# A change to a kernel

A Trainium2 kernel in raw Bass for eight cores. Each change is traced through the code before it is run; then its result is given, and at the end why.

## The inputs

From the reference program:

~~~python
D_MODEL = 1024
BATCH = 4
SEQ = 8192
DEPTH = 1
ATT_HEADS = 8
ATT_KV_HEADS = 2
ATT_HEAD_DIM = 64
WINDOW = 128
ATT_BLOCK = 128
RET_HEADS = 4
RET_QK_DIM = 64
RET_V_DIM = 128
RET_CHUNK = 128
ROT_BASE = 10000.0
ATT_WIDTH = ATT_HEADS * ATT_HEAD_DIM
ATT_KV_WIDTH = ATT_KV_HEADS * ATT_HEAD_DIM
RET_QK_WIDTH = RET_HEADS * RET_QK_DIM
RET_WIDTH = RET_HEADS * RET_V_DIM
MIX_WIDTH = ATT_WIDTH + RET_WIDTH
IN_SPLITS = (ATT_WIDTH, ATT_KV_WIDTH, ATT_KV_WIDTH, ATT_WIDTH,
             RET_QK_WIDTH, RET_QK_WIDTH, RET_WIDTH, RET_WIDTH)
IN_WIDTH = sum(IN_SPLITS)
RMS_EPS = 1e-6
GN_EPS = 1e-6
NEG_INF = -1e30
kernel_name = "hymba_swa_sink_retention_hybrid"
def setup_inputs(seed: int = 0) -> dict:
    key = jax.random.key(seed)
    ks = jax.random.split(key, 8)
    x = jax.random.normal(ks[0], (BATCH, SEQ, D_MODEL), jnp.float32)
    norm_g = 1.0 + 0.02 * jax.random.normal(ks[1], (DEPTH, D_MODEL), jnp.float32)
    w_in = jax.random.normal(ks[2], (DEPTH, D_MODEL, IN_WIDTH), jnp.float32) * D_MODEL ** -0.5
    att_sinks = 0.5 * jax.random.normal(ks[3], (DEPTH, ATT_HEADS), jnp.float32)
    ret_gn_g = 1.0 + 0.02 * jax.random.normal(ks[4], (DEPTH, RET_WIDTH), jnp.float32)
    w_out = jax.random.normal(ks[5], (DEPTH, MIX_WIDTH, D_MODEL), jnp.float32) * MIX_WIDTH ** -0.5
    final_g = 1.0 + 0.02 * jax.random.normal(ks[6], (D_MODEL,), jnp.float32)
    return {"x": x, "norm_g": norm_g, "w_in": w_in, "att_sinks": att_sinks,
            "ret_gn_g": ret_gn_g, "w_out": w_out, "final_g": final_g}
~~~

## The kernel

This version passes the check below. Parts that the changes do not touch are left out, as marked.

~~~python
import math
from contextlib import ExitStack
import numpy as np
import ml_dtypes
import concourse.bass as bass
import concourse.mybir as mybir
from concourse.bass_utils import run_bass_kernel_spmd
F32 = mybir.dt.float32
BF16 = mybir.dt.bfloat16
AF = mybir.ActivationFunctionType
ALU = mybir.AluOpType
AX = mybir.AxisListType
D = 1024
NCORES = 8
SEQ = 8192
HALF = SEQ // 2
CH = 128
RMS_EPS = 1e-6
GN_EPS = 1e-6
NEG = -30000.0
ATT_SCALE = 64 ** -0.5
A_RV, A_AK, A_AV, A_AQ = 0, 512, 640, 768
B_AZ, B_RZ, B_RQ, B_RK = 0, 512, 1024, 1280
WA = 1280
WB = 1536
WP = 1280
NX = 7
NTB = 5
NST = 3
NKV = 4
LAG = 2
PIECES = [(0, 0), (1, 0), (0, 1), (2, 0), (3, 0), (1, 1), (4, 0), (5, 0), (2, 1), (6, 0), (7, 0), (3, 1), (4, 1), (5, 1),
          (6, 1), (7, 1)]
NHD = 3
DE = D + 8
SEMS = (
# ... lines 37 to 49 left out
    def __init__(self, e):
        self.e = e
        self.level = {}
    def wait_ge(self, sem, n):
        if n > self.level.get(sem.name, 0):
            self.e.wait_ge(sem, n)
            self.level[sem.name] = n
def build_program(NP, NM):
    NT = NP + NM
    nc = bass.Bass("TRN2", target_bir_lowering=False)
    es = ExitStack()
    def dram(name, shape, dt, kind="ExternalInput"):
        return nc.dram_tensor(name, list(shape), dt, kind=kind).ap()
# ... lines 63 to 80 left out
    def sb(name, shape, dt):
        return es.enter_context(nc.sbuf_tensor(name, list(shape), dt))
    def slots(name, n, shape, dt):
        return [sb(f"{name}{i}", shape, dt) for i in range(n)]
# ... lines 85 to 118 left out
    rotw = sb("rotw0", [128, 512], F32)
    qkp = slots("qkp", 2, [128, 512], BF16)
    qT = slots("qT", 2, [128, 2, 128], BF16)
    kTp = slots("kTp", 2, [128, 2, 2, 128], BF16)
    rv = slots("rv", 3, [128, 512], BF16)
    gate_all = sb("gate", [128, 2048], F32)
    gate = [gate_all[:, i * 1024:(i + 1) * 1024] for i in range(2)]
    dkt = sb("dkt", [128, NP * 4], F32)
    dkr = sb("dkr", [128, 4 * 8], F32)
    ssq = sb("ssq", [128, 8], F32)
    rr = sb("rr", [128, 8], F32)
    PT = [[sb(f"PT{i}_{u}", [128, 1024], BF16) for u in range(2)] for i in range(2)]
    qk_pre = [PT[1][i // 2][:, (i % 2) * 512:(i % 2 + 1) * 512] for i in range(4)]
    sqq = sb("sqq0", [128, 512], BF16)
    sqk = sb("sqk0", [128, 128], BF16)
    Mq = slots("Mq", 2, [128, 2], F32)
    Mk = slots("Mk", 3, [128, 2], F32)
    tmpc = slots("tmpc", 2, [128, 8], F32)
    negC = slots("negC", 2, [128, 2], F32)
    osq = sb("osq0", [128, 4, 132], F32)
    esk = slots("esk", 2, [128, 8], F32)
    scD = slots("scD", 2, [128, 512], BF16)
    Sst = sb("Sst", [128, 2, 128], F32)
    Sdec = sb("Sdec", [128, 2, 128], F32)
    Sbf = slots("Sbfp", 2, [128, 2, 2, 128], BF16)
    den = slots("den", 2, [128, 16], F32)
    gns = slots("gns", 2, [128, 12], F32)
    gg = sb("gg0", [128, 512], F32)
    mix = slots("mix", 2, [128, D], BF16)
    mixT = slots("mixT", 2, [128, D], BF16)
    yy = slots("yy", 2, [128, DE], F32)
    stat2 = slots("stat2", 2, [128, 4], F32)
    ring = PT[0] + [mixT[0]] + hm + mix + [mixT[1]]
    NHS = len(ring)
    ring = [ring[(i - NP) % NHS] for i in range(NHS)]
    Gbf, GT = yy[0][:, 0:D].bitcast(BF16), yy[1][:, 0:D].bitcast(BF16)
    def hh(c):
        return ring[c % NHS]
    def r_col(c):
        return rst[:, c % 8:c % 8 + 1]
    ps = es.enter_context(nc.psum_tensor("ps", [128, 8 * 512], F32))
    bank = [ps[:, i * 512:(i + 1) * 512] for i in range(8)]
    RING = (0, 1, 2, 7)
    def ring_bank(k):
        return bank[RING[k % 4]]
    def pairs(m):
        return (3, 5) if m % 2 == 0 else (5, 3)
    def two(b):
        return ps[:, b * 512:(b + 2) * 512]
    s = {n: es.enter_context(nc.semaphore(n)) for n in SEMS}
    block = es.enter_context(nc.Block())
    def tbx(c):
        return (4, 0, 1, 2, 3)[(c - NP) % NTB]
    def hte_dve(c):
        return c < 6 or c % 3 != 2
    def n_hte(c, dve):
        return sum(1 for i in range(c + 1) if hte_dve(i) == dve)
    def piece_after(c):
        return 2 + (c - 5) // 5 * 2 + (c % 5 == 3) if c >= 5 and c % 5 in (1, 3) else None
    def piece_of(n):
        return PIECES[n - 2]
    def piece_at(i):
        return piece_after(i + LAG) if i + LAG < NP + 2 else None
    def values_at(i):
        n = piece_at(i)
        return piece_of(n)[0] if n is not None and piece_of(n)[1] == 0 else None
    def wait_rows(w, c):
        w.wait_ge(s["hh_d"], min(c + 1, NHD))
        if c >= NHD:
            w.wait_ge(s["hh_p"], c + 1 - NHD)
    def w_piece(n):
        return wstage[n % NST], s[f"ws{n % NST}"], 16 * (n // NST + 1)
    def sp_program(e):
        w = Passed(e)
        def load_x(c):
            if c >= NX:
                if c - NX < NP:
                    wait_rows(w, c - NX)
                    w.wait_ge(s["sqx"], c - NX + 1)
                else:
                    w.wait_ge(s["yy1"], c - NX - NP + 1)
            e.dma_start(out=xs[c % NX][:, 0:D], in_=x_d[c * CH:(c + 1) * CH, :]).then_inc(s[f"xl{c % NX}"], 16)
        def load_w(n):
            st, q, _ = w_piece(n)
            if n >= NST:
                free_stage(n - NST)
            if n < 2:
                e.dma_start(out=st[:, 0:1024], in_=wk_d[:, n * 1024:(n + 1) * 1024]).then_inc(q, 16)
            elif n < 18:
                kb, part = piece_of(n)
                e.dma_start(out=st[:, :], in_=wr_d[kb * 128:(kb + 1) * 128, part * WP:(part + 1) * WP]).then_inc(q, 16)
            else:
                kb = n - 18
                e.dma_start(out=st[:, 0:D], in_=wo_d[kb * 128:(kb + 1) * 128, :]).then_inc(q, 16)
        def free_stage(n):
            if n < 2:
                w.wait_ge(s["wk"], 4 * (n + 1))
            elif n < 18:
                kb, part = piece_of(n)
                if part == 0:
                    w.wait_ge(s["wv"], kb + 1)
                    w.wait_ge(s["wa"], kb + 1)
                else:
                    w.wait_ge(s["wb"], kb + 1)
            else:
                w.wait_ge(s["wo"], n - 18 + 1)
        def load_tb(c):
            if c < NP + NTB:
                if c > NP:
                    w.wait_ge(s["rotw"], NP // 2 - 4 + c - NP)
            else:
                w.wait_ge(s["rotw"], NP // 2 + c - NTB - NP + 1)
            e.dma_start(out=tb[tbx(c)], in_=tab_d[(c - NP) * CH:(c - NP + 1) * CH, :]).then_inc(s[f"tl{tbx(c)}"], 16)
        def load_cs(i):
            e.dma_start(out=gate_all[:, i * 512:(i + 1) * 512], in_=cs_d[:, i * 512:(i + 1) * 512]).then_inc(s[f"cs{i}"], 16)
        def load_xT(c):
            m = c - NP
            if m >= 2:
                w.wait_ge(s["hTc"], m - 1)
            elif m == 1:
                w.wait_ge(s["g"], NP - NHS + 1 + max(i for i in range(NHS) if ring[(NP - NHS + i) % NHS] in hm))
            e.dma_start(out=xT[m % 2], in_=xT_d[m * CH:(m + 1) * CH, :]).then_inc(s[f"xt{m % 2}"], 16)
        def store_r(c):
            n = c - NP + 1
            w.wait_ge(s["rstd"], n + 1)
            e.dma_start(out=r_d[n:n + 1, :].rearrange("o t -> t o"), in_=r_col(c)).then_inc(s[f"rs{n % 2}"], 16)
        def load_r(c):
            n = c - NP + 1
            w.wait_ge(s[f"rs{n % 2}"], 16 * (n // 2 + 1))
            if n >= 3:
                w.wait_ge(s["kT"], (n - 2))
            e.dma_start(out=Rb[n % 3][:, :], in_=r_d[n:n + 1, :].partition_broadcast(128)).then_inc(s[f"rl{n % 3}"], 16)
        load_x(0)
        e.dma_start(out=ident_bf[:, :], in_=idb_d[:, :]).then_inc(s["ident"], 16)
        e.dma_start(out=g_col[:, :], in_=g_d[:, :]).then_inc(s["gcol"], 16)
        load_w(0)
        load_w(1)
        load_x(1)
        e.dma_start(out=dkt[:, :], in_=dk_d[:, :]).then_inc(s["dkt"], 16)
        load_cs(0)
        for c in range(2, NP + 2):
            load_x(c)
            if piece_after(c) is not None:
                load_w(piece_after(c))
            if c in (7, 14, 21):
                load_cs(c // 7)
            if c == 10:
                e.dma_start(out=gn_col[:, 0:4], in_=gn_d[:, :]).then_inc(s["late0"], 16)
                e.dma_start(out=sinks[:, :], in_=snk_d[:, :]).then_inc(s["late1"], 16)
            if c == NP - 3:
                load_xT(NP)
        store_r(NP - 1)
        load_r(NP - 1)
        store_r(NP)
        load_r(NP)
        load_w(14)
        load_tb(NP)
        load_w(15)
        load_xT(NP + 1)
        load_w(16)
        store_r(NP + 1)
        load_w(17)
        for i, (t, d) in ((2, (cdtab, cd_d)), (3, (masks, msk_d)), (4, (causal, cz_d))):
            e.dma_start(out=t[:, :], in_=d[:, :]).then_inc(s[f"late{i}"], 16)
        load_r(NP + 1)
        load_x(NP + 2)
        load_tb(NP + 1)
        load_xT(NP + 2)
        load_w(18)
        load_x(NP + 3)
        load_tb(NP + 2)
        load_w(19)
        e.dma_start(out=fg_rep[:, :], in_=fg_d[:, :]).then_inc(s["late5"], 16)
        store_r(NP + 2)
        load_r(NP + 2)
        for n in range(20, 26):
            load_w(n)
        def store(m):
            w.wait_ge(s["fin"], m + 1)
            e.dma_start(out=out_d[m * CH:(m + 1) * CH, :], in_=yy[m % 2][:, 0:D]).then_inc(s[f"st{m % 2}"], 16)
        for t in range(NM):
            if t + 4 < NM:
                load_x(NP + t + 4)
            if t + 3 < NM:
                load_xT(NP + t + 3)
                load_tb(NP + t + 3)
                store_r(NP + t + 3)
            if t >= 3:
                store(t - 3)
            if t + 3 < NM:
                load_r(NP + t + 3)
        store(NM - 3)
        store(NM - 2)
        for h in range(2):
            w.wait_ge(s["fin"], NM + h)
            e.dma_start(out=out_d[(NM - 1) * CH:NM * CH, h * 512:(h + 1) * 512],
                        in_=yy[(NM - 1) % 2][:, h * 512:(h + 1) * 512]).then_inc(s[f"sl{h}"], 16)
        n0 = (NM - 1 + 1) // 2
        e.wait_ge(s["st0"], 16 * n0)
        e.wait_ge(s["st1"], 16 * (NM - 1 - n0))
        e.wait_ge(s["sl0"], 16)
        e.wait_ge(s["sl1"], 16)
    def pe_program(e):
        w = Passed(e)
        def rows_of(c):
            if c < NP:
                w.wait_ge(s["hTe_d"], n_hte(c, True))
                w.wait_ge(s["hTe_a"], n_hte(c, False))
            else:
                w.wait_ge(s["hTc"], c - NP + 1)
        def by_token(out, W, w0, n, c):
            for kb in range(8):
                last = e.matmul(out, lhsT=hT[c % 2][:, kb * 128:(kb + 1) * 128], rhs=W[:, kb, w0:w0 + n],
                                start=(kb == 0), stop=(kb == 7))
            return last
        def by_feature(out, W, w0, c):
            for kb in range(8):
                last = e.matmul(out, lhsT=W[:, kb, w0:w0 + 128], rhs=hT[c % 2][:, kb * 128:(kb + 1) * 128],
                                start=(kb == 0), stop=(kb == 7))
            return last
        def transposes(c):
            wait_rows(w, c)
            if c >= 2:
                w.wait_ge(s["hTe_d"], n_hte(c - 2, True))
                w.wait_ge(s["hTe_a"], n_hte(c - 2, False))
            if c == 0:
                w.wait_ge(s["ident"], 16)
            pb = bank[c % 2].bitcast(BF16)
            for kb in range(8):
                last = e.transpose(pb[:, kb * 128:(kb + 1) * 128], hh(c)[:, kb * 128:(kb + 1) * 128], ident_bf[:])
            last.then_inc(s["tp"], 1)
        def prefix_keys(c):
            b = bank[RING[2 + (c // 2) % 2]]
            rows_of(c)
            if c == 0:
                w.wait_ge(s["wk"], 8)
            if c % 2 == 0 and c >= 4:
                w.wait_ge(s["rotw"], c // 2 - 1)
            by_token(b[:, (c % 2) * 256:(c % 2 + 1) * 256], Wb, B_RK, 256, c).then_inc(s["kp"], 1)
        def prefix_state(c):
            w.wait_ge(s["qkb"], c // 2 + 1)
            for j in range(2):
                for half in range(2):
                    last = e.matmul(bank[3 + j * 2 + half],
                                    lhsT=qk_pre[(c // 2) % 4][:, (c % 2) * 256 + j * 128:(c % 2) * 256 + (j + 1) * 128],
                                    rhs=hh(c)[:, half * 512:(half + 1) * 512], start=(c == 0), stop=(c == NP - 1))
            last.then_inc(s["g"], 1)
        def key_value(c, b, done):
            by_feature(b[:, 0:128], Wa, A_AK, c)
            by_token(b[:, 128:256], Wa, A_AV, 128, c).then_inc(done, 1)
        for i in range(NP):
            if i >= 5:
                prefix_state(i - 5)
            transposes(i)
            if i >= 1:
                prefix_keys(i - 1)
        prefix_state(NP - 5)
        prefix_keys(NP - 1)
        w.wait_ge(s["wa"], 8)
        w.wait_ge(s["rotw"], NP // 2 - 1)
        key_value(NP - 1, bank[2], s["akav_p"])
        prefix_state(NP - 4)
        def project(j):
            c = NP + j
            b = ring_bank(0)
            rows_of(c)
            if j >= 1:
                w.wait_ge(s["grz"], j)
            else:
                w.wait_ge(s["hTe_d"], n_hte(NP - 2, True))
                w.wait_ge(s["hTe_a"], n_hte(NP - 2, False))
            for q in range(4):
                last = by_feature(b[:, q * 128:(q + 1) * 128], Wa, A_AQ + q * 128, c)
            last.then_inc(s["aq"], 1)
            if j == 0:
                w.wait_ge(s["sqk"], 1)
                w.wait_ge(s["rotw"], NP // 2)
                e.matmul(bank[7][:, 0:128], lhsT=ones_bf[:], rhs=sqk[:], start=True, stop=True).then_inc(s["nkp"], 1)
            else:
                w.wait_ge(s["qkTe"], 3 * j)
            key_value(c, ring_bank(1), s["akav"])
            if j > 0:
                queries_keys(j)
            if j == 0:
                w.wait_ge(s["Mk"], 1)
                w.wait_ge(s["wv"], 8)
            elif j <= 3:
                w.wait_ge(s["gaz"], j)
            else:
                w.wait_ge(s["yy1"], j - 3)
            by_token(ring_bank(3), Wa, A_RV, 512, c).then_inc(s["rvp"], 1)
            w.wait_ge(s["sqq"], j + 1)
            e.matmul(ring_bank(4)[:, 0:512], lhsT=ones_bf[:], rhs=sqq[:], start=True, stop=True).then_inc(s["nq"], 1)
            w.wait_ge(s["va"], j + 2)
            w.wait_ge(s["sqk"], j + 2)
            e.matmul(ring_bank(5)[:, 0:128], lhsT=ones_bf[:], rhs=sqk[:], start=True, stop=True).then_inc(s["nk"], 1)
        def queries_keys(j):
            if j == 0:
                w.wait_ge(s["kT"], 1)
                w.wait_ge(s["va"], 1)
                w.wait_ge(s["wb"], 8)
            elif j <= 2:
                w.wait_ge(s["rotw"], NP // 2 + j)
            elif j == 3:
                w.wait_ge(s["mixTe"], 1)
            else:
                w.wait_ge(s["yy0"], j - 3)
            by_token(ring_bank(2), Wb, B_RQ, 512, NP + j).then_inc(s["rqrk"], 1)
        def gates(j):
            c = NP + j
            w.wait_ge(s["rv"], j + 1)
            by_token(ring_bank(7), Wb, B_AZ, 512, c).then_inc(s["az"], 1)
            w.wait_ge(s["Mq"], j + 1)
            by_token(ring_bank(8), Wb, B_RZ, 512, c).then_inc(s["rz"], 1)
        def mix_transposes(m, b):
            w.wait_ge(s["mixr"], m + 1)
            w.wait_ge(s["rotw"], NP // 2 + min(m + 3, NM))
            if m == NM - 2:
                w.wait_ge(s["yy0"], m - 1)
            pb = b.bitcast(BF16)
            for kb in range(8):
                last = e.transpose(pb[:, kb * 128:(kb + 1) * 128], mix[m % 2][:, kb * 128:(kb + 1) * 128], ident_bf[:])
            last.then_inc(s["mt"], 1)
        def last_transposes(part, b):
            if part == 0:
                w.wait_ge(s["mixa"], NM)
                w.wait_ge(s["exp0"], NM)
            else:
                w.wait_ge(s["mixr"], NM)
                w.wait_ge(s["yy1"], NM - 2)
            pb = b.bitcast(BF16)
            for kb in range(4 * part, 4 * part + 4):
                last = e.transpose(pb[:, kb * 128:(kb + 1) * 128], mix[(NM - 1) % 2][:, kb * 128:(kb + 1) * 128], ident_bf[:])
            last.then_inc(s["mt"], 1)
        def query_key_transposes(j):
            p = ring_bank(9).bitcast(BF16)
            w.wait_ge(s["qkb"], NP // 2 + j + 1)
            w.wait_ge(s["Mk"], j + 2)
            for i in range(4):
                last = e.transpose(p[:, i * 128:(i + 1) * 128], qkp[j % 2][:, i * 128:(i + 1) * 128], ident_bf[:])
            last.then_inc(s["qkt"], 1)
        def scores(m):
            x, y = pairs(m)
            w.wait_ge(s["aqT"], m + 1)
            for blk, first in ((0, x), (1, y)):
                slot = (NP + m - 1 + blk) % NKV
                if blk == 0:
                    if m == 0:
                        w.wait_ge(s["gte_d"], 1)
                        w.wait_ge(s["gte_a"], 1)
                        w.wait_ge(s["late3"], 16)
                    else:
                        w.wait_ge(s["mixa"], m)
                else:
                    w.wait_ge(s["kT"], m + 2)
                    if m == 0:
                        w.wait_ge(s["s0"], 2)
                    else:
                        w.wait_ge(s["gg"], m)
                        w.wait_ge(s["sst"], 2 * m)
                masked = m == 0 and blk == 0
                for g in range(2):
                    if masked:
                        e.matmul(bank[first + g], lhsT=ident_bf[:], rhs=masks[:], start=True, stop=False)
                for g in range(2):
                    h = slice(g * 64, (g + 1) * 64)
                    last = e.matmul(bank[first + g], lhsT=kTa[slot][h, :], rhs=aqT[m % 2][h, :], start=not masked, stop=True)
                last.then_inc(s["sc0"] if blk == 0 else s["sc1"], 1)
        def retention_scores(m):
            b = bank[pairs(m)[0]]
            w.wait_ge(s["qkTe"], 3 * (m + 1))
            w.wait_ge(s["exp0"], m + 1)
            for j in range(2):
                for r in range(2):
                    q = r * 2 + j
                    last = e.matmul(b[:, q * 128:(q + 1) * 128], lhsT=kTp[m % 2][:, r, j, :], rhs=qT[m % 2][:, j, :],
                                    start=True, stop=True)
            last.then_inc(s["scT"], 1)
        def values(m):
            pair = two(pairs(m)[1])
            w.wait_ge(s["sel"], 2 * m + 1)
            w.wait_ge(s["va"], m + 2)
            for g in range(2):
                for j in range(4):
                    for blk in range(2):
                        last = e.matmul(pair[:, g * 512 + j * 65:g * 512 + (j + 1) * 65],
                                        lhsT=PT[m % 2][blk][:, g * 512 + j * 128:g * 512 + (j + 1) * 128],
                                        rhs=Vaug[(NP + m - 1 + blk) % NKV][:, g, :], start=(blk == 0), stop=(blk == 1))
            last.then_inc(s["pv"], 1)
        def retention_out(m):
            b = bank[pairs(m)[0]]
            w.wait_ge(s["scD"], m + 1)
            w.wait_ge(s["sbf"], 2 * (m + 1))
            for j in range(2):
                both = b.rearrange("p (r j e) -> p j r e", r=2, j=2)[:, j]
                e.matmul(both, lhsT=qT[m % 2][:, j, :], rhs=Sbf[m % 2][:, j, :, :], start=True, stop=False, skip_group_check=True)
                for r in range(2):
                    q = r * 2 + j
                    last = e.matmul(b[:, q * 128:(q + 1) * 128], lhsT=scD[m % 2][:, q * 128:(q + 1) * 128],
                                    rhs=rv[m % 3][:, q * 128:(q + 1) * 128], start=False, stop=True, skip_group_check=True)
            last.then_inc(s["orr"], 1)
        def state(m):
            b = bank[pairs(m)[0] + 1]
            for j in range(2):
                last = e.matmul(b[:, j * 256:(j + 1) * 256], lhsT=qkp[m % 2][:, (2 + j) * 128:(3 + j) * 128],
                                rhs=rv[m % 3][:].rearrange("p (r j e) -> p j r e", r=2, j=2)[:, j], start=True, stop=True)
            last.then_inc(s["kv"], 1)
# ... lines 526 to 546 left out
        def first_state_transposes():
            for j in range(2):
                w.wait_ge(s["gbf_a"], 2)
                w.wait_ge(s["gbf_d"], 2)
                pb = bank[3 + j].bitcast(BF16)
                for kb in range(8):
                    last = e.transpose(pb[:, kb * 128:(kb + 1) * 128],
                                       Gbf[:, j * 1024 + kb * 128:j * 1024 + (kb + 1) * 128], ident_bf[:])
                last.then_inc(s["gt"], 1)
        def first_state():
            for j in range(2):
                w.wait_ge(s["gte_d"] if j == 0 else s["gte_a"], 1)
                for kb in range(8):
                    last = e.matmul(bank[5][:, j * 256:(j + 1) * 256],
                                    lhsT=GT[:, j * 1024 + kb * 128:j * 1024 + (kb + 1) * 128],
                                    rhs=Wa[:, kb, A_RV:A_RV + 512].rearrange("p (r j e) -> p j r e", r=2, j=2)[:, j],
                                    start=(kb == 0), stop=(kb == 7))
            last.then_inc(s["gf"], 1)
# ... lines 565 to 584 left out
            retention_out(t)
            query_key_transposes(t + 1)
            if t >= 2:
                output(t - 2, out_banks)
        m = NM - 1
        scores(m)
        retention_scores(m)
        mix_transposes(m - 1, ring_bank(6))
        output(m - 2, (ring_bank(0), ring_bank(1)))
        values(m)
        retention_out(m)
        output(m - 1, out_banks)
        x, y = pairs(m)
        last_transposes(0, bank[x + 1])
        last_transposes(1, ring_bank(1))
        output(m, (bank[y], bank[y + 1]), 0, 4)
        output(m, (bank[y], bank[y + 1]), 4, 8)
    def act_program(e):
        w = Passed(e)
        def square_x(c):
            sx = c % NX
            w.wait_ge(s[f"xl{sx}"], 16 * (c // NX + 1))
            if c == 0:
                w.wait_ge(s["ebias"], 1)
            if 8 <= c < NP + 8:
                w.wait_ge(s["rr"], (c - 8) // 2 + 1)
            if c >= NP + 7:
                w.wait_ge(s["rstd"], c - 6 - NP)
            if c >= 1:
                w.wait_ge(s["sqx"], c)
            if c >= NP + 6:
                w.wait_ge(s["sqy"], c - NP - 5)
            e.activation(out=junk[:, 0:D + 1], in_=xs[sx][:, 0:D + 1], func=AF.Square,
                         accum_out=ssq[:, c % 8:c % 8 + 1]).then_inc(s["sqx"], 1)
        def evict_rows(c):
            w.wait_ge(s["tp"], c + 1)
            if c >= 2:
                w.wait_ge(s["kp"], c - 1)
            e.activation(out=hT[c % 2][:], in_=bank[c % 2].bitcast(BF16)[:, 0:1024], func=AF.Copy).then_inc(s["hTe_a"], 1)
        def cast_keys(n):
            st, q, v = w_piece(n)
            w.wait_ge(q, v)
            w.wait_ge(s["gs"], 1)
            for i in range(4):
                kb = n * 4 + i
                e.activation(out=Wb[:, kb, B_RK:WB], in_=st[:, i * 256:(i + 1) * 256], func=AF.Copy,
                             scale=g_col[:, kb:kb + 1]).then_inc(s["wk"], 1)
        def cast_rest(n):
            st, q, v = w_piece(n)
            kb, part = piece_of(n)
            col = g_col[:, kb:kb + 1]
            w.wait_ge(q, v)
            if part == 0:
                e.activation(out=Wa[:, kb, A_AK:WA], in_=st[:, A_AK:WA], func=AF.Copy, scale=col).then_inc(s["wa"], 1)
            else:
                w.wait_ge(s["gh"], 1)
                e.activation(out=Wb[:, kb, 0:B_RK], in_=st[:, :], func=AF.Copy, scale=gh_col[:, kb:kb + 1]).then_inc(s["wb"], 1)
        def cast_out(kb):
            st, q, v = w_piece(18 + kb)
            w.wait_ge(q, v)
            if kb < 4:
                e.activation(out=Wo[:, kb, :], in_=st[:, 0:D], func=AF.Copy).then_inc(s["wo"], 1)
            else:
                w.wait_ge(s["gnc"], 1)
                e.activation(out=Wo[:, kb, :], in_=st[:, 0:D], func=AF.Copy, scale=gn_col[:, kb:kb + 1]).then_inc(s["wo"], 1)
        def square_queries(j):
            w.wait_ge(s["aqT"], j + 1)
            if j >= 1:
                w.wait_ge(s["nq"], j)
            e.activation(out=sqq[:], in_=aqT[j % 2][:], func=AF.Square).then_inc(s["sqq"], 1)
        def evict_values(c, b):
            n = c - NP + 1
            w.wait_ge(s["rstd"], n + 1)
            if n >= 1:
                w.wait_ge(s["akav"], n)
            w.wait_ge(s["kT"], n + 1)
            e.activation(out=Vaug[c % NKV][:, :, 0:64], in_=b[:, 128:256].rearrange("p (g d) -> p g d", g=2),
                         func=AF.Copy, scale=r_col(c)).then_inc(s["va"], 1)
            if n >= 2:
                w.wait_ge(s["nk"], n - 1)
            elif n == 1:
                w.wait_ge(s["nkp"], 1)
            e.activation(out=sqk[:], in_=kTa[c % NKV][:], func=AF.Square).then_inc(s["sqk"], 1)
        def evict_rv(j):
            w.wait_ge(s["rvp"], j + 1)
            e.activation(out=rv[j % 3][:], in_=ring_bank(3), func=AF.Copy, scale=r_col(NP + j)).then_inc(s["rv"], 1)
        def evict_mix(m):
            w.wait_ge(s["mt"], m + 1)
            if m >= 2:
                w.wait_ge(s["o1"], m - 1)
            e.activation(out=mixT[m % 2][:], in_=ring_bank(6).bitcast(BF16)[:, 0:1024], func=AF.Copy).then_inc(s["mixTe"], 1)
        def evict_queries_keys(j):
            w.wait_ge(s["qkt"], j + 1)
            if j >= 2:
                w.wait_ge(s["orr"], j - 1)
            p = ring_bank(9).bitcast(BF16).rearrange("p (a t) -> p a t", t=128)
            if j == 0:
                w.wait_ge(s["setup"], 1)
            e.activation(out=qT[j % 2][:], in_=p[:, 0:2, :], func=AF.Copy).then_inc(s["qkTe"], 1)
            for r in range(2):
                h = slice(r * 64, (r + 1) * 64)
                e.activation(out=kTp[j % 2][h, r, :, :], in_=p[h, 2:4, :], func=AF.Copy).then_inc(s["qkTe"], 1)
        def gates(j):
            for gi in range(2):
                w.wait_ge(s["az"] if gi == 0 else s["rz"], j + 1)
                e.activation(out=gate[j % 2][:, gi * 512:(gi + 1) * 512], in_=ring_bank(7 + gi), func=AF.Tanh,
                             scale=r_col(NP + j)).then_inc(s["tanh"], 1)
        def exponentials(m, blk):
            w.wait_ge(s["sc0"] if blk == 0 else s["sc1"], m + 1)
            w.wait_ge(s["negC"], m + 1)
            e.activation(out=PT[m % 2][blk][:], in_=two(pairs(m)[blk]), func=AF.Exp, bias=negC[m % 2][:, 0:1],
                         scale=ATT_SCALE).then_inc(s["exp0"] if blk == 0 else s["exp1"], 1)
        def sink(m):
            if m == 0:
                w.wait_ge(s["late1"], 16)
            e.activation(out=esk[m % 2][:], in_=sinks[:], func=AF.Exp, bias=negC[m % 2][:, 0:1], scale=1.0).then_inc(s["esk"], 1)
        def square_retention(m):
            w.wait_ge(s["orr"], m + 1)
            if m >= 1:
                w.wait_ge(s["gns"], m)
            e.activation(out=osq[:, :, 0:128], in_=bank[pairs(m)[0]].rearrange("p (h e) -> p h e", h=4),
                         func=AF.Square).then_inc(s["osq"], 1)
        def state(m):
            if m == 0:
                w.wait_ge(s["s0"], 2)
            else:
                w.wait_ge(s["sst"], 2 * m)
            if m >= 2:
                w.wait_ge(s["orr"], m - 1)
            for r in range(2):
                h = slice(r * 64, (r + 1) * 64)
                e.activation(out=Sbf[m % 2][h, :, r, :], in_=Sst[h, :, :], func=AF.Copy).then_inc(s["sbf"], 1)
        def square_y(m):
            w.wait_ge(s["yy1"], m + 1)
            if m >= 1:
                w.wait_ge(s["sqy"], m)
            w.wait_ge(s["sqx"], min(NT, NP + m + 6) if m < NM - 6 else NT)
            e.activation(out=junk[:, 0:D + 1], in_=yy[m % 2][:, 0:D + 1], func=AF.Square,
                         accum_out=stat2[m % 2][:, 0:1]).then_inc(s["sqy"], 1)
        square_x(0)
        cast_keys(0)
        cast_keys(1)
        square_x(1)
        square_x(2)
        square_x(3)
        for i in range(NP):
            if not hte_dve(i):
                evict_rows(i)
            if i + 4 < NP + 2:
                square_x(i + 4)
            if piece_at(i) is not None:
                cast_rest(piece_at(i))
        for i in range(NP, NP + 2):
            if piece_at(i) is not None:
                cast_rest(piece_at(i))
        w.wait_ge(s["akav_p"], 1)
        evict_values(NP - 1, bank[2])
        square_queries(0)
        evict_values(NP, ring_bank(1))
        evict_rv(0)
        cast_rest(14)
        for i in range(2):
            w.wait_ge(s["g"], NP)
            e.activation(out=Gbf[:, 2 * i * 512:(2 * i + 1) * 512], in_=bank[3 + 2 * i], func=AF.Copy).then_inc(s["gbf_a"], 1)
        cast_rest(15)
        w.wait_ge(s["gt"], 2)
        e.activation(out=GT[:, 1024:2048], in_=bank[4].bitcast(BF16)[:, 0:1024], func=AF.Copy).then_inc(s["gte_a"], 1)
        cast_rest(16)
        cast_rest(17)
        exponentials(0, 0)
        sink(0)
        exponentials(0, 1)
        square_x(NP + 2)
        gates(0)
        evict_queries_keys(0)
        cast_out(0)
        square_queries(1)
        evict_values(NP + 1, ring_bank(1))
        for kb in range(1, 4):
            cast_out(kb)
        for t in range(NM):
            j, c = t + 1, NP + t + 3
            if t > 0:
                exponentials(t, 0)
                sink(t)
                exponentials(t, 1)
            if t >= 3:
                square_y(t - 3)
            if 1 < j < NM:
                square_queries(j)
                evict_values(NP + j, ring_bank(1))
            if c < NT:
                square_x(c)
            if j < NM:
                evict_rv(j)
            if t == 0:
                state(0)
            if 1 <= t:
                evict_mix(t - 1)
            if j < NM:
                gates(j)
            square_retention(t)
            if j < NM:
                evict_queries_keys(j)
                state(j)
            if t < 2:
                cast_out(4 + 2 * t)
                cast_out(5 + 2 * t)
            elif t == 2:
                w.wait_ge(s["late5"], 16)
                e.activation(out=fg_rep[:], in_=fg_rep[:], func=AF.Copy, scale=math.sqrt(D)).then_inc(s["fgs"], 1)
        square_y(NM - 3)
        w.wait_ge(s["mt"], NM)
        w.wait_ge(s["o1"], NM - 2)
        e.activation(out=mixT[(NM - 1) % 2][:, 0:512], in_=bank[pairs(NM - 1)[0] + 1].bitcast(BF16)[:, 0:512],
                     func=AF.Copy).then_inc(s["mixTe"], 1)
        square_y(NM - 2)
        square_y(NM - 1)
    def dve_program(e):
        w = Passed(e)
        def rows(c):
            w.wait_ge(s[f"xl{c % NX}"], 16 * (c // NX + 1))
            e.tensor_copy(out=hh(c)[:], in_=xs[c % NX][:, 0:D]).then_inc(s["hh_d"], 1)
        def norm_squared(p):
            q = 2 * p % 8
            if p >= 4:
                w.wait_ge(s["dkr"], p - 3)
            w.wait_ge(s["sqx"], 2 * p + 2)
            e.reciprocal(out=rr[:, q:q + 2], in_=ssq[:, q:q + 2]).then_inc(s["rr"], 1)
        def key_scale(p):
            w.wait_ge(s["rr"], p + 1)
            w.wait_ge(s["dkt"], 16)
            if p >= 4:
                w.wait_ge(s["gen"], 2 * (p - 3))
            q = 2 * p % 8
            e.tensor_tensor(out=dkr[:, q * 4:q * 4 + 8].rearrange("p (c h) -> p c h", c=2),
                            in0=dkt[:, p * 8:p * 8 + 8].rearrange("p (c h) -> p c h", c=2),
                            in1=rr[:, q:q + 2].unsqueeze(2).to_broadcast([128, 2, 4]), op=ALU.mult).then_inc(s["dkr"], 1)
        def evict_rows(c):
            w.wait_ge(s["tp"], c + 1)
            if c >= 2:
                w.wait_ge(s["kp"], c - 1)
            e.tensor_copy(out=hT[c % 2][:], in_=bank[c % 2].bitcast(BF16)[:, 0:1024]).then_inc(s["hTe_d"], 1)
        def value_parts(kb):
            st, q, n = w_piece(2 + PIECES.index((kb, 0)))
            return g_col[:, kb:kb + 1], st[:, 0:512].rearrange("p (h e) -> p h e", h=4), q, n
        def value_sum(kb):
            col, v, q, n = value_parts(kb)
            w.wait_ge(q, n)
            if kb >= 1:
                w.wait_ge(s["wv"], kb)
            e.tensor_reduce(out=vmean[:], in_=v, axis=AX.X, op=ALU.add).then_inc(s["rvsum"], 1)
        def value_mean(kb):
            w.wait_ge(s["gs"], 1)
            w.wait_ge(s["rvsum"], kb + 1)
            e.tensor_scalar(out=vmean[:], in0=vmean[:], scalar1=g_col[:, kb:kb + 1], scalar2=1.0 / 128, op0=ALU.mult,
                            op1=ALU.mult).then_inc(s["rvmean"], 1)
        def centred_values(kb):
            col, v, _, _ = value_parts(kb)
            w.wait_ge(s["rvmean"], kb + 1)
            e.scalar_tensor_tensor(out=Wa[:, kb, 0:512].rearrange("p (h e) -> p h e", h=4), in0=v, scalar=col,
                                   in1=vmean[:].unsqueeze(2).to_broadcast([128, 4, 128]), op0=ALU.mult,
                                   op1=ALU.subtract).then_inc(s["wv"], 1)
        def rotation_products(n, b, t3, u4, w4):
            src = b.rearrange("p (g t i) -> p g t i", g=8, t=2)
            cC = tb[t3][:, 0:256].rearrange("p (g i) -> p g i", g=8)
            cS = tb[t3][:, 256:512].rearrange("p (g i) -> p g i", g=8)
            w.wait_ge(s["qkb"], n)
            e.tensor_tensor(out=u4, in0=src, in1=cC.unsqueeze(2).to_broadcast([128, 8, 2, 32]), op=ALU.mult).then_inc(s["rotu"], 1)
            e.tensor_tensor(out=w4, in0=src, in1=cS.unsqueeze(2).to_broadcast([128, 8, 2, 32]), op=ALU.mult).then_inc(s["rotw"], 1)
        def rotation_sums(n, u4, w4, outs, split):
            w.wait_ge(s["rotw"], n + 1)
            e.tensor_tensor(out=outs[0], in0=split(u4[:, :, 0, :]), in1=split(w4[:, :, 1, :]), op=ALU.subtract).then_inc(s["qka"], 1)
            e.tensor_tensor(out=outs[1], in0=split(w4[:, :, 0, :]), in1=split(u4[:, :, 1, :]), op=ALU.add).then_inc(s["qkb"], 1)
        u4 = rotu[:].rearrange("p (g t i) -> p g t i", g=8, t=2)
        w4 = rotw[:].rearrange("p (g t i) -> p g t i", g=8, t=2)
        def prefix_products(p):
            w.wait_ge(s["kp"], 2 * p + 2)
            w.wait_ge(s["gen"], 2 * p + 2)
            rotation_products(p, bank[RING[2 + p % 2]], p % 4, u4, w4)
        def prefix_sums(p):
            o = qk_pre[p % 4].rearrange("p (g t i) -> p g t i", g=8, t=2)
            rotation_sums(p, u4, w4, [o[:, :, t, :] for t in range(2)], lambda v: v)
        def rotate_main(j):
            o = qkp[j % 2][:].rearrange("p (g t i) -> p g t i", g=8, t=2)
            w.wait_ge(s["rqrk"], j + 1)
            w.wait_ge(s[f"tl{tbx(NP + j)}"], 16 * (j // NTB + 1))
            w.wait_ge(s["tbr"], j + 1)
            rotation_products(NP // 2 + j, ring_bank(2), tbx(NP + j), u4, w4)
            if j >= 2:
                w.wait_ge(s["qkt"], j - 1)
                w.wait_ge(s["kv"], j - 1)
            rotation_sums(NP // 2 + j, u4, w4,
                     [o[:, :, t, :] for t in range(2)], lambda v: v)
        def evict_queries(j):
            w.wait_ge(s["aq"], j + 1)
            w.wait_ge(s[f"rl{(j + 1) % 3}"], 16 * ((j + 1) // 3 + 1))
            if j >= 2:
                w.wait_ge(s["sc1"], j - 1)
            e.tensor_tensor(out=aqT[j % 2][:].rearrange("p (j t) -> p j t", j=4),
                            in0=ring_bank(0).rearrange("p (j t) -> p j t", j=4),
                            in1=Rb[(j + 1) % 3][:].unsqueeze(1).to_broadcast([128, 4, 128]), op=ALU.mult).then_inc(s["aqT"], 1)
        def evict_keys(c, b):
            n = c - NP + 1
            w.wait_ge(s[f"rl{n % 3}"], 16 * (n // 3 + 1))
            if n >= 1:
                w.wait_ge(s["akav"], n)
            if n >= NKV:
                w.wait_ge(s["sc1"], n - NKV + 1)
            e.tensor_tensor(out=kTa[c % NKV][:], in0=b[:, 0:128], in1=Rb[n % 3][:], op=ALU.mult).then_inc(s["kT"], 1)
        def key_norm(n, c, b):
            e.tensor_reduce(out=Mk[c % 3][:, 0:1], in_=b[:, 0:128], axis=AX.X, op=ALU.max).then_inc(s["Mk"], 1)
        def query_norm(j):
            w.wait_ge(s["nq"], j + 1)
            e.tensor_reduce(out=Mq[j % 2][:, 0:1], in_=ring_bank(4)[:, 0:512], axis=AX.X, op=ALU.max).then_inc(s["Mq"], 1)
        def gate(j, gi):
            o = gate_slot(j, gi)
            w.wait_ge(s["tanh"], 2 * j + gi + 1)
            e.scalar_tensor_tensor(out=o, in0=o, scalar=1.0, in1=ring_bank(7 + gi), op0=ALU.add,
                                   op1=ALU.mult).then_inc(s["gaz"] if gi == 0 else s["grz"], 1)
        def gate_slot(j, gi):
            return gate_all[:, (j % 2) * 1024 + gi * 512:(j % 2) * 1024 + (gi + 1) * 512]
        def key_max(j):
            w.wait_ge(s["nk"], j + 1)
            key_norm(j + 1, NP + j, ring_bank(5))
        def key_pair(j):
            c, T = NP + j, tmpc[j % 2]
            w.wait_ge(s["Mk"], j + 2)
            e.tensor_tensor(out=T[:, 0:1], in0=Mk[c % 3][:, 0:1], in1=Mk[(c - 1) % 3][:, 0:1], op=ALU.max).then_inc(s["t1"], 1)
        def norm_sum(j):
            T = tmpc[j % 2]
            w.wait_ge(s["t1"], j + 1)
            w.wait_ge(s["Mq"], j + 1)
            e.tensor_tensor(out=T[:, 2:3], in0=T[:, 0:1], in1=Mq[j % 2][:, 0:1], op=ALU.add).then_inc(s["t2"], 1)
        def bound(j):
            w.wait_ge(s["t2"], j + 1)
            if j == 0:
                w.wait_ge(s["sk3"], 1)
            e.tensor_scalar(out=negC[j % 2][:, 0:1], in0=tmpc[j % 2][:, 2:3], scalar1=cst[:, 2:3], scalar2=negsinkmax[:],
                            op0=ALU.mult, op1=ALU.min).then_inc(s["negC"], 1)
        def causal_scores(m):
            w.wait_ge(s["scT"], m + 1)
            if m == 0:
                w.wait_ge(s["late4"], 16)
            e.tensor_tensor(out=scD[m % 2][:], in0=bank[pairs(m)[0]], in1=causal[:], op=ALU.mult).then_inc(s["scD"], 1)
        def weights_of(m):
            v = two(pairs(m)[1]).rearrange("p (g x) -> p g x", g=2)[:, :, 0:260].rearrange("p g (j d) -> p g j d", j=4)
            return v, den[m % 2]
        def denominator(m):
            v, d = weights_of(m)
            w.wait_ge(s["pv"], m + 1)
            w.wait_ge(s["esk"], m + 1)
            e.tensor_tensor(out=d[:].rearrange("p (t g j) -> p t g j", t=2, g=2)[:, 0], in0=v[:, :, :, 64],
                            in1=esk[m % 2][:].rearrange("p (g j) -> p g j", g=2), op=ALU.add).then_inc(s["den"], 1)
        def inverse(m):
            d = den[m % 2]
            w.wait_ge(s["den"], m + 1)
            e.reciprocal(out=d[:, 8:16], in_=d[:, 0:8]).then_inc(s["rec"], 1)
        def gate_weights(m):
            ga = gate_slot(m, 0).rearrange("p (h d) -> p h d", h=8)
            w.wait_ge(s["rec"], m + 1)
            w.wait_ge(s["gaz"], m + 1)
            e.scalar_tensor_tensor(out=ga, in0=ga, scalar=r_col(NP + m), in1=den[m % 2][:, 8:16].unsqueeze(2).to_broadcast([128, 8, 64]),
                                   op0=ALU.mult, op1=ALU.mult).then_inc(s["ga"], 1)
        def attention_mix(m):
            v, _ = weights_of(m)
            w.wait_ge(s["ga"], m + 1)
            if m >= 2:
                w.wait_ge(s["mt"], m - 1)
            e.tensor_tensor(out=mix[m % 2][:, 0:512].rearrange("p (g j d) -> p g j d", g=2, j=4), in0=v[:, :, :, 0:64],
                            in1=gate_slot(m, 0).rearrange("p (g j d) -> p g j d", g=2, j=4), op=ALU.mult).then_inc(s["mixa"], 1)
        def gated_retention(m):
            w.wait_ge(s["osq"], m + 1)
            w.wait_ge(s["grz"], m + 1)
            if m >= 1:
                w.wait_ge(s["mixr"], m)
            e.scalar_tensor_tensor(out=gg[:], in0=bank[pairs(m)[0]], scalar=r_col(NP + m), in1=gate_slot(m, 1), op0=ALU.mult,
                                   op1=ALU.mult).then_inc(s["gg"], 1)
        def next_state(m, r):
            h = slice(r * 64, (r + 1) * 64)
            kv = bank[pairs(m)[0] + 1].rearrange("p (j r e) -> p j r e", j=2, r=2)
            w.wait_ge(s["kv"], m + 1)
            w.wait_ge(s["sbf"], 2 * (m + 1))
            w.wait_ge(s["sdec"], m + 1)
            e.tensor_tensor(out=Sst[h, :, :], in0=Sdec[h, :, :], in1=kv[h, :, r, :], op=ALU.add).then_inc(s["sst"], 1)
        def group_norm(m):
            w.wait_ge(s["osq"], m + 1)
            e.tensor_reduce(out=gns[m % 2][:, 0:4], in_=osq[:, :, 0:129], axis=AX.X, op=ALU.add).then_inc(s["gns"], 1)
        def retention_mix(m):
            w.wait_ge(s["gpow"], m + 1)
            w.wait_ge(s["gg"], m + 1)
            e.tensor_tensor(out=mix[m % 2][:, 512:1024].rearrange("p (h e) -> p h e", h=4),
                            in0=gg[:].rearrange("p (h e) -> p h e", h=4),
                            in1=gns[m % 2][:, 8:12].unsqueeze(2).to_broadcast([128, 4, 128]), op=ALU.mult).then_inc(s["mixr"], 1)
        def residual(m):
            x, y = pairs(NM - 1)
            banks = {NM - 3: (ring_bank(0), ring_bank(1)), NM - 1: (bank[y], bank[y + 1])}.get(m, (ring_bank(10), ring_bank(11)))
            for half in range(2):
                w.wait_ge(s["o0"] if half == 0 else s["o1"], m + 1)
                if m >= 2:
                    w.wait_ge(s[f"st{m % 2}"], 16 * (m // 2))
                e.tensor_tensor(out=yy[m % 2][:, half * 512:(half + 1) * 512], in0=banks[half],
                                in1=xs[(NP + m) % NX][:, half * 512:(half + 1) * 512], op=ALU.add).then_inc(
                                    s["yy0"] if half == 0 else s["yy1"], 1)
        def finish(m):
            w.wait_ge(s["ypow"], m + 1)
            if m == 0:
                w.wait_ge(s["fgs"], 1)
            y = yy[m % 2]
            for a, z in ((0, D),) if m < NM - 1 else ((0, 512), (512, D)):
                e.scalar_tensor_tensor(out=y[:, a:z], in0=y[:, a:z], scalar=stat2[m % 2][:, 2:3], in1=fg_rep[:, a:z],
                                       op0=ALU.mult, op1=ALU.mult).then_inc(s["fin"], 1)
# ... lines 997 to 1103 left out
    def pool_program(e):
# ... lines 1105 to 1120 left out
        def rows(c):
            w.wait_ge(s[f"xl{c % NX}"], 16 * (c // NX + 1))
            if c >= NHS:
                w.wait_ge(s["g"], c - NHS + 1)
            e.tensor_copy(out=hh(c)[:], in_=xs[c % NX][:, 0:D]).then_inc(s["hh_p"], 1)
        def row_scale(c):
            w.wait_ge(s["sqx"], c + 1)
            e.tensor_tensor(out=r_col(c), in0=ssq[:, c % 8:c % 8 + 1], in1=neghalf[:, 0:1], op=ALU.pow).then_inc(s["rstd"], 1)
        def decayed_state(m):
            if m == 0:
                w.wait_ge(s["late2"], 16)
                w.wait_ge(s["s0"], 2)
            else:
                w.wait_ge(s["sst"], 2 * m)
            e.tensor_tensor(out=Sdec[:], in0=Sst[:], in1=cdtab[:].rearrange("p (j x) -> p j x", j=2), op=ALU.mult).then_inc(s["sdec"], 1)
        def scaled_table(j):
            c = NP + j
            w.wait_ge(s[f"tl{tbx(c)}"], 16 * (j // NTB + 1))
            w.wait_ge(s["rstd"], j + 2)
            e.tensor_scalar(out=tb[tbx(c)], in0=tb[tbx(c)], scalar1=r_col(c), scalar2=None, op0=ALU.mult).then_inc(s["tbr"], 1)
        def transposed_rows(c):
            m = c - NP
            w.wait_ge(s[f"xt{m % 2}"], 16 * (m // 2 + 1))
            if m < 2:
                w.wait_ge(s["kp"], NP - 1 + m)
                if m == 1:
                    w.wait_ge(s["akav_p"], 1)
            else:
                w.wait_ge(s["rz"], m - 1)
            e.tensor_copy(out=hT[c % 2][:], in_=xT[m % 2]).then_inc(s["hTc"], 1)
        def prefix_table(p):
            c = 2 * p
            w.wait_ge(s[f"cs{c // 8}"], 16)
            w.wait_ge(s["dkr"], p + 1)
            if p >= 4:
                w.wait_ge(s["rotw"], p - 3)
            for k in range(2):
                o = tb[p % 4][:, k * 256:(k + 1) * 256].rearrange("p (c h i) -> p c h i", c=2, h=4)
                cs = gate_all[:, c * 64:(c + 2) * 64].rearrange("p (c k i) -> p k c i", c=2, k=2)[:, k]
                dk = dkr[:, c % 8 * 4:c % 8 * 4 + 8].rearrange("p (c h) -> p c h", c=2)
                e.tensor_tensor(out=o, in0=cs.unsqueeze(2).to_broadcast([128, 2, 4, 32]),
                                in1=dk.unsqueeze(3).to_broadcast([128, 2, 4, 32]), op=ALU.mult).then_inc(s["gen"], 1)
        def band(m, blk):
            w.wait_ge(s["exp0"] if blk == 0 else s["exp1"], m + 1)
            sgn, op = (1, ALU.is_gt) if blk == 0 else (-1, ALU.is_ge)
            p = PT[m % 2][blk][:]
            e.affine_select(out=p, in_=p, pattern=[[0, 8], [-sgn, 128]], compare_op=op, fill=0.0, base=0,
                            channel_multiplier=sgn).then_inc(s["sel"], 1)
        def group_scale(m):
            w.wait_ge(s["gns"], m + 1)
            if m >= 2:
                w.wait_ge(s["mixr"], m - 1)
            G = gns[m % 2]
            e.tensor_tensor(out=G[:, 8:12], in0=G[:, 0:4], in1=neghalf[:, 0:4], op=ALU.pow).then_inc(s["gpow"], 1)
        def out_scale(m):
            w.wait_ge(s["sqy"], m + 1)
            if m >= 2:
                w.wait_ge(s["fin"], m - 1)
            st = stat2[m % 2]
            e.tensor_tensor(out=st[:, 2:3], in0=st[:, 0:1], in1=neghalf[:, 0:1], op=ALU.pow).then_inc(s["ypow"], 1)
# ... lines 1181 to 1218 left out
def _perm_ret_qk():
    idx = []
    for h in range(4):
        base = h * 64
        idx += [base + 2 * i for i in range(32)] + [base + 2 * i + 1 for i in range(32)]
    return np.array(idx)
def _head_order():
    return np.concatenate([np.arange(128) + 128 * (2 * j + r) for r in range(2) for j in range(2)])
def _prefix_tables(pos0_list):
    theta = (1.0 / (10000.0 ** np.linspace(0.0, 1.0, 32, dtype=np.float32))).astype(np.float32)
    gam = 1.0 - 2.0 ** (-5.0 - np.arange(4, dtype=np.float64))
    n_all = len(pos0_list)
    cs = np.zeros((128, n_all, 2, 32), np.float32)
    dk = np.zeros((128, n_all, 4), np.float32)
    for n, p0 in enumerate(pos0_list):
        pos = (p0 + np.arange(128)).astype(np.float32)
        ang = pos[:, None] * theta[None, :]
        cs[:, n, 0], cs[:, n, 1] = np.cos(ang), np.sin(ang)
        dk[:, n] = gam[None, :] ** ((n_all - 1 - n) * 128.0 + 127.0 - np.arange(128.0)[:, None]) / 8.0
    return cs.reshape(128, n_all * 64), dk.reshape(128, n_all * 4)
# ... lines 1239 to 1254 left out
def _static_consts():
# ... lines 1256 to 1259 left out
    t4 = lambda a: np.tile(a, (1, 4))
# ... lines 1261 to 1303 left out
def _shared(norm_g, w_in, att_sinks, ret_gn_g, w_out, final_g):
    sc = _static_consts()
    wk, wr, wo = _prep_weights(w_in, w_out)
    rep = lambda v: np.ascontiguousarray(np.broadcast_to(np.asarray(v, np.float32).reshape(1, -1), (128, np.asarray(v).size)))
    common = dict(w_k=wk, w_r=wr, w_o=wo, g_col=np.ascontiguousarray(np.asarray(norm_g, np.float32).reshape(8, 128).T), fg_rep=rep(final_g), gn_col=np.ascontiguousarray(np.asarray(ret_gn_g, np.float32).reshape(-1)[_head_order()].reshape(4, 128).T),
                  sinks_rep=rep(att_sinks), causal01=sc["causal"], cdtab=sc["cdtab"],
                  ident_bf=sc["ident"].astype(ml_dtypes.bfloat16))
    return dict(sc=sc, common=common)
_PROG = {}
def kernel(x, norm_g, w_in, att_sinks, ret_gn_g, w_out, final_g):
    x = np.asarray(x, np.float32)
    B = x.shape[0]
    NP = NM = HALF // CH
# ... lines 1317 to 1330 left out
~~~

## The check

Each version is built for the chip and then run in the instruction-level simulator with its race detector on. The run must end, and the outputs must be finite and agree with the reference within bounds. A version can fail by a data race, a semaphore race, a deadlock, NaN or inf, wrong values, a read of memory that it has not written, or a refusal by the build. The simulator fills memory that was never written with NaN and refuses most reads of bytes that still belong to an earlier tile.

## Change 1, to the kernel above

~~~diff
--- before.py
+++ after.py
@@ -757,11 +757,8 @@
         square_x(NP + 2)
         gates(0)
         evict_queries_keys(0)
-        cast_out(0)
         square_queries(1)
         evict_values(NP + 1, ring_bank(1))
-        for kb in range(1, 4):
-            cast_out(kb)
         for t in range(NM):
             j, c = t + 1, NP + t + 3
             if t > 0:
@@ -788,8 +785,8 @@
                 evict_queries_keys(j)
                 state(j)
             if t < 2:
-                cast_out(4 + 2 * t)
-                cast_out(5 + 2 * t)
+                for kb in range(4 * t, 4 * t + 4):
+                    cast_out(kb)
             elif t == 2:
                 w.wait_ge(s["late5"], 16)
                 e.activation(out=fg_rep[:], in_=fg_rep[:], func=AF.Copy, scale=math.sqrt(D)).then_inc(s["fgs"], 1)
~~~

### Trace

1. Hunk 1 removes `cast_out(0)` after `evict_queries_keys(0)` and the `for kb in range(1, 4)` loop after `evict_values(NP + 1, ring_bank(1))`, both on ScalarE. Hunk 2 replaces, for t < 2, `cast_out(4 + 2 * t)` and `cast_out(5 + 2 * t)` by `cast_out(kb)` for kb in 4t..4t+3. Touched: `Wo`, `wstage`, semaphores `ws0`..`ws2` and `wo`. No shape, bank or tile changes.

2. Sizes: NP = NM = 4096 / 128 = 32, NX = 7, NST = 3. Previously `wo` reached 4 before the ScalarE loop, 6 at the end of t = 0, 8 at the end of t = 1. Now it is 0 entering the loop, 4 at the end of t = 0 and 8 at the end of t = 1. All eight casts still run, in the order 0..7.

3. Operands: `cast_out(kb)` reads `w_piece(18 + kb)`, stage (18 + kb) % 3, with value 16 * ((18 + kb) // 3 + 1). For kb = 0 that is stage 0 at 112; for kb = 4, piece 22, stage 1 at 128. The instruction is an unchanged ScalarE copy from SBUF to SBUF. The removed waits travel with their casts, and the `gnc` wait for kb >= 4 stays inside the function. ScalarE's `Passed` levels only rise on each stage semaphore, so no needed wait is dropped.

4. Does a stage get overwritten before its later cast? `load_w(n)` calls `free_stage(n - 3)`, and for n - 3 >= 18 that is `w.wait_ge(s["wo"], n - 18 + 1)` with the freed index. So loads 21, 22, 23, 24, 25 wait for `wo` >= 1, 2, 3, 4, 5. The overwrite is held by completion of the cast, so no race appears; the question becomes one of progress.

5. Where do those loads sit on the sync queue? `for n in range(20, 26): load_w(n)` stands before SP's `for t in range(NM)`, whose first statement is `load_x(NP + t + 4)`. SP executes waits in its own program order, so `load_x(36)`, `load_xT(35)`, `load_tb(35)` and `store_r(35)` are all issued only after `load_w(25)` passes `wo` >= 5.

6. Does t = 0 on ScalarE complete? It runs `square_x(35)`, as c = NP + 3; x tile 35 was loaded by `load_x(NP + 3)` before `load_w(19)`. `evict_rv(1)`, `state(0)`, `gates(1)`, `square_retention(0)`, `evict_queries_keys(1)` and `state(1)` use tiles 32 and 33, whose x, xT, table and r loads also precede `load_w(20)`. Piece 18 is loaded, so cast 0 can run, then `wo` = 1 frees load 21 (piece 21 is cast 3's source). The casts 1 and 2 use pieces 19 and 20, both issued already. The trip ends with `wo` = 4.

7. After that trip SP issues loads 22, 23 and 24 (needing 2, 3, 4). `load_w(25)` calls `free_stage(22)`, which is `wo` >= 5. The fifth increment is `cast_out(4)`, now at the tail of t = 1.

8. ScalarE at t = 1 has j = 2 and c = NP + 4 = 36. `if c < NT: square_x(c)` runs before the casts. It waits `xl1` (36 % 7 = 1) for 16 * (36 // 7 + 1) = 96. Loads into slot 1 before SP's loop are tiles 1, 8, 15, 22 and 29, giving 80. The sixth is tile 36, the `load_x(NP + t + 4)` of SP's t = 0, behind `load_w(25)`.

9. The cycle: ScalarE's `square_x(36)` waits for `load_x(36)`; SP is at `wo` >= 5 before it; `cast_out(4)` follows `square_x(36)` on ScalarE, and the Trainium skill gives ScalarE's queue as strict FIFO. No other printed line increments `wo`. Before the change `cast_out(4)` ended t = 0, so SP got past `load_w(25)` before t = 1.

10. Could anything break it? Every other `xl1` increment would have to come from `load_x`, and SP is its only printed issuer. `output` is left out, but PE's first call is `output(t - 2)` at t = 2, later than the stall.

11. Weighing: the casts' data stay correctly ordered, and nothing found in them races. The circular wait of step 9 holds on every schedule and is met in trip t = 1. The expectation is that ScalarE and SP stop there for ever, and the other engines stall behind them.

Verdict before the run: it deadlocks (chance of passing: 2 in 100).

### Result

The version deadlocked.

~~~text
DeadlockException: Deadlock detected!
simulate(): machine quiescent with 5 timeline(s) still parked — deadlock:
  Core 0: ACT waits for SP, SP waits for ACT.
  Core 0: ACT is stuck at I-6461 (EventSemaphore, just before kernel.py:617): xl1 (Sem101) is 80 and must be >= 96. SP I-11063 (DMACopy, kernel.py:200) would add 16, but comes 4 instructions after I-11059, where SP is stuck; 3 more instructions would add to it.
  Core 0: SP is stuck at I-11059 (EventSemaphore, just before kernel.py:212): wo (Sem155) is 4 and must be >= 5. ACT I-6485 (Activation, kernel.py:649) would add 1, but comes 24 instructions after I-6461, where ACT is stuck; 3 more instructions would add to it.
  Core 0: DVE is stuck at I-8140 (EventSemaphore, just before kernel.py:900): tanh (Sem163) is 4 and must be >= 5. ACT I-6470 (Activation, kernel.py:690) would add 1, but comes 9 instructions after I-6461, where ACT is stuck; 59 more instructions would add to it.
  Core 0: PE is stuck at I-1176 (EventSemaphore, just before kernel.py:331): rv (Sem162) is 2 and must be >= 3. ACT I-6466 (Activation, kernel.py:670) would add 1, but comes 5 instructions after I-6461, where ACT is stuck; 29 more instructions would add to it.
  Core 0: PL is stuck at I-10274 (EventSemaphore, just before kernel.py:1147): xt1 (Sem116) is 16 and must be >= 32. SP I-11065 (DMACopy, kernel.py:240) would add 16, but comes 6 instructions after I-11059, where SP is stuck; 14 more instructions would add to it.
~~~

## Trying a fix

Step 9 found it: ACT waits for `xl1` at 80 of 96, SP for `wo` at 4 of 5. `load_w(25)` must follow what ACT's trip 1 needs, including `load_xT(NP + 4)`, yet precede `store_r(NP + 5)`, whose square follows cast 7. Trip 1, before `store_r`, satisfies both.

~~~diff
--- before.py
+++ after.py
@@ -292,5 +292,5 @@
         store_r(NP + 2)
         load_r(NP + 2)
-        for n in range(20, 26):
+        for n in range(20, 25):
             load_w(n)
         def store(m):
@@ -303,4 +303,6 @@
                 load_xT(NP + t + 3)
                 load_tb(NP + t + 3)
+                if t == 1:
+                    load_w(25)
                 store_r(NP + t + 3)
             if t >= 3:
~~~

Tile 36 is now requested before SP waits for `wo` >= 5, so `square_x(36)` and then cast 4 can run; load 25 follows and feeds cast 7. The wait for the freed stage stays. The new risk is that `store_r(36)` and `load_r(36)` come later, but queries of tile 36 are first projected in PE's trip 3. Left-out Pool and DVE order likely agrees, leaving a small chance of a second cycle. Chance of passing: 90 in 100.

The patched version passed the check.

The run confirms that both parked waits are met and the outputs agree; the patched version was not run on a chip. It cures the fault and keeps the 4+4 casts. It gives up piece 25's place before the loop and leaves `store_r(NP + 4)` behind `wo` >= 5. "must follow ... including `load_xT(NP + 4)`" guesses at left-out Pool order: the printed lines require only `load_x(NP + 4)` first. The forecast's "PE's trip 3" also rests on left-out lines.

## Why change 1 failed

A load issued on an in-order queue may wait for a stage to be freed only if the engine that frees it can do so without a load queued behind that wait. The rule comes from `free_stage` in SP's program order and from ScalarE's strict FIFO. Before the change, `cast_out(4)` ran in trip t = 0, which needs only loads issued ahead of piece 25, so SP reached its loop.

A chip would hang too: the code's semaphore waits form the cycle on in-order instruction streams, and the hang page of the Trainium skill names unsatisfiable waits as a cause.

The trace in hindsight. The forecast of a deadlock was right, by the real cause. Steps 5 and 8 and the cycle in step 9 decided it and hold. Steps 2, 7 and 9 each have a false detail that does not touch the cycle. Step 2 says that all eight casts still run and that `wo` is 8 at the end of t = 1, but casts 4 to 7 never run here and `wo` stays at 4. Step 7 puts loads 22 and 23 after the trip, though they need only `wo` >= 2 and 3, which casts 1 and 2 supply within it. Step 9 says `cast_out(4)` ended t = 0 before the change, but `cast_out(5)` came after it. The result settles the question of progress raised in step 4: `load_w(25)` does not get its freed stage. Step 10 touched the left-out `output`, but the verdict did not rest on it. The patched version moves that one load and leaves the casts as the change placed them, and it passed, which fits the cycle of step 9.

To carry over. When stage-freeing work is moved later on one engine, take each count of that work that the loading queue waits for, and check that the engine reaches it without needing any load queued behind that wait.
